# A change to a kernel

A Trainium2 kernel in Tile. Each change is traced through the code before it is run; then its result is given, and at the end why.

## The inputs

From the reference program:

~~~python
D_MODEL = 1024
BATCH = 1
SEQ = 512
DEPTH = 2
DEC_BATCH = 8
DEC_SEQ = 1
PAST_LEN = 4096
PAGE_SIZE = 128
D_PLE = 256
N_CONV_LAYERS = (DEPTH + 1) // 2
N_ATTN_LAYERS = DEPTH // 2
CONV_W = 31
N_HEADS = 16
HEAD_DIM = D_MODEL // N_HEADS
N_KV = 4
HPG = N_HEADS // N_KV
KV_W = N_KV * HEAD_DIM
Q_W = N_HEADS * HEAD_DIM
IN_COLS = Q_W + 6 * KV_W + 3 * N_HEADS
CMP_STRIDE = 16
CMP_LEN = 2 * CMP_STRIDE
CMP_HID = 2 * HEAD_DIM
SLC_BLOCK = 64
N_SELECT = 16
WINDOW = 512
NUM_BUCKETS = 32
MAX_DISTANCE = 128
D_FF = 4 * D_MODEL
EPS = 1e-6
SCALE = HEAD_DIM ** -0.5
WIN_QBLOCK = 128
SEL_QBLOCK = 32
kernel_name = 'hybrid_conformer_nsa_decode_step'
~~~

The reference program's inputs, by name, type and shape:

~~~text
x_prompt: float32 [1, 512, 1024]
x_sample: float32 [8, 1, 1024]
cache_cmp_k: float32 [1, 320, 128, 4, 64]
cache_cmp_v: float32 [1, 320, 128, 4, 64]
cache_slc_k: float32 [1, 320, 128, 4, 64]
cache_slc_v: float32 [1, 320, 128, 4, 64]
state_win_k: float32 [1, 8, 512, 4, 64]
state_win_v: float32 [1, 8, 512, 4, 64]
state_conv: float32 [1, 8, 30, 1024]
page_table: int32 [8, 32]
p_prompt: float32 [2, 1, 512, 256]
p_sample: float32 [2, 8, 1, 256]
rel_table: float32 [32, 16]
norm_mix: float32 [2, 1024]
norm_ffn: float32 [2, 1024]
norm_ple: float32 [2, 1024]
norm_final: float32 [1024]
conv_w1: float32 [1, 1024, 2048]
conv_b1: float32 [1, 2048]
conv_dw: float32 [1, 31, 1024]
conv_dwb: float32 [1, 1024]
conv_ln_g: float32 [1, 1024]
conv_ln_b: float32 [1, 1024]
conv_w2: float32 [1, 1024, 1024]
conv_b2: float32 [1, 1024]
attn_w_in: float32 [1, 1024, 2608]
attn_w_out: float32 [1, 1024, 1024]
cmpk_w1: float32 [1, 2048, 128]
cmpk_pe: float32 [1, 32, 64]
cmpk_w2: float32 [1, 128, 64]
cmpv_w1: float32 [1, 2048, 128]
cmpv_pe: float32 [1, 32, 64]
cmpv_w2: float32 [1, 128, 64]
mlp_up: float32 [2, 1024, 4096]
mlp_down: float32 [2, 4096, 1024]
ple_proj: float32 [2, 256, 1024]
ple_gate: float32 [2, 1024, 1024]
~~~

## The kernel

This version passes the check below. Parts that the changes do not touch are left out, as marked.

~~~python
from contextlib import ExitStack, contextmanager
from itertools import chain
import numpy as np
import concourse.bass as bass
import concourse.tile as tile
from concourse import mybir
from concourse.bass import ds
F32 = mybir.dt.float32
F32R = mybir.dt.float32r
I32 = mybir.dt.int32
AF = mybir.ActivationFunctionType
OP = mybir.AluOpType
AX = mybir.AxisListType
PSUM = bass.MemoryType.PSUM
D = 1024
T = 520
TP = 512
H = 260
NB = 8
EPS = 1e-6
BUCKET_FROM = list(range(17)) + [19, 21, 24, 27, 31, 35, 40, 46, 52, 59, 67, 77, 87, 99, 113]
SLOT = 4160
NEAR = 256
EVAC = 8
CRAW = 3
CHI = 5
class Build:
    def __init__(self, tc, A, O, stage=99):
        self.tc, self.nc, self.A, self.O, self.stage = tc, tc.nc, A, O, stage
        self.second = False
        self.turn = {}
        self.side = []
        self.prio = {"main": 0, "fill": 1 << 20, "late": 1 << 21}
    @contextmanager
    def at(self, name):
        tc = self.tc
        keep, tc.cur_priority = tc.cur_priority, self.prio[name]
        yield
        self.prio[name], tc.cur_priority = tc.cur_priority, keep
    def split(self, hi, lo, src, scale=None):
        nc = self.nc
        if scale is None:
            nc.scalar.copy(hi, src)
            nc.vector.tensor_sub(lo, src, hi.bitcast(F32))
        else:
            nc.scalar.activation(hi, src, AF.Copy, scale=scale)
            nc.vector.scalar_tensor_tensor(lo, src, scale, hi.bitcast(F32), op0=OP.mult, op1=OP.subtract)
    def mm3(self, out, wh, wl, xh, xl, start, stop):
        mm = self.nc.tensor.matmul
        mm(out, wh, xh, start=start, stop=False)
        mm(out, wh, xl, start=False, stop=False)
        mm(out, wl, xh, start=False, stop=stop)
    def units(self, src, n, per=2, first=0):
        u, c = 0, src.shape[2]
        while u < n:
            m = 1 if u < first else min(per, n - u)
            raw = self.wraw.tile([128, per, c], F32, name="wraw")
            load = self.nc.sync.dma_start(raw[:, :m], src[u:u + m].rearrange("u p c -> p u c"))
            if self.side:
                with self.tc.issue_after(load.ins):
                    self.nc.sync.dma_start(*self.side.pop())
            for i in range(m):
                yield raw[:, i]
            u += m
    def wsplit(self, raw):
        h = self.wp.tile([128, 8, 128], F32R, name="wh")
        l = self.wp.tile([128, 8, 128], F32R, name="wl")
        self.split(h, l, raw.rearrange("p (k c) -> p k c", k=8))
        return h, l
    def gemm(self, ps, wh, wl, k0, X, kx, n, start, stop):
        for k in range(n):
            xh, xl = X[(kx + k) // 4]
            kk = (kx + k) % 4
            for hf in range(2):
                s = slice(hf * H, hf * H + H)
                self.mm3(ps[:, hf, :H], wh[:, k0 + k, :], wl[:, k0 + k, :], xh[:, kk, s], xl[:, kk, s],
                         start and k == 0, stop and k == n - 1)
    def slot(self, i, dt, name):
        return self.slots.tile([128, SLOT], dt, name=name, tag=f"s{i}", bufs=1)
    def pair(self, i, name):
        t = self.slot(i, F32R, name)
        return (t[:, :2080].rearrange("p (k t) -> p k t", k=4), t[:, 2080:4160].rearrange("p (k t) -> p k t", k=4))
    def mmps(self):
        return self.ps.tile([128, 2, 512], F32, name="mm", tag="mm", bufs=self.nmm)
    def aux(self):
        return self.ps.tile([128, 512], F32, name="aux", tag="aux", bufs=2)
    def v2(self, t):
        return t.rearrange("p (a b) -> p a b", a=2)
    def tmp(self, name, dt=F32, bufs=2, n=T):
        if self.second:
            i = self.turn[name] = self.turn.get(name, -1) + 1
            k = {"acc": 0, "ta": 2, "tg": 4, "sq": 6, "scale": 7}[name] + i % bufs
            return self.P[1][:, k * T:k * T + T]
        return self.st.tile([128, n], dt, name=name, tag=name, bufs=bufs)
    def sq_add(self, k, src):
        nc = self.nc
        if k == 0:
            self.acc = self.tmp("acc")
            nc.scalar.activation(self.acc, src, AF.Square)
        else:
            q = self.tmp("sq", bufs=1)
            nc.scalar.activation(q, src, AF.Square)
            nc.vector.tensor_add(self.acc, self.acc, q)
    def colsum(self, src):
        ps = self.mmps()
        for hf in range(2):
            self.nc.tensor.matmul(ps[:, hf, :H], self.ones, src[:, hf * H:hf * H + H], start=True, stop=True)
        return ps
    def inv_ms(self, root):
        nc = self.nc
        if self.second:
            ps = [self.aux()[:, :H] for _ in range(2)]
            for hf in range(2):
                nc.tensor.matmul(ps[hf], self.ones, self.acc[:, hf * H:hf * H + H], start=True, stop=True)
        else:
            ps = self.colsum(self.acc)
            ps = [ps[:, hf, :H] for hf in range(2)]
        r = self.tmp("scale", bufs=1)
        for hf in range(2):
            h = r[:, hf * H:hf * H + H]
            nc.vector.tensor_scalar(h, ps[hf], 1.0 / D, EPS, op0=OP.mult, op1=OP.add)
            if root:
                nc.scalar.activation(h, h, AF.Sqrt)
            nc.vector.reciprocal(h, h)
        return r
    def products(self, units, n, X, use, norm=None, first=None):
        if first is None:
            first = 1 if self.second or not norm else 2
        ps = {}
        def product(i):
            wh, wl = self.wsplit(next(units))
            ps[i] = self.mmps()
            self.gemm(ps[i], wh, wl, 0, X, 0, 8, True, True)
# ... lines 134 to 137 left out
        for i in range(n):
            if i >= first:
                product(i)
            use(i, ps.pop(i))
    def run(self):
        tc, nc, A, O = self.tc, self.nc, self.A, self.O
        self.xs = nc.dram_tensor("x_scratch", (128, 8, T), F32, kind="Internal").ap()
        with ExitStack() as ctx:
            pool = lambda n, c=ctx, bufs=1, **kw: c.enter_context(tc.tile_pool(name=n, bufs=bufs, **kw))
            self.const = pool("const")
            self.slots = pool("slots")
            banks = ExitStack()
            self.ps = pool("ps", banks, space=PSUM)
            self.nmm = 3
            right = ExitStack()
            self.wraw = pool("wraw", right, 2, side="right")
            self.wp = pool("wp", right, 2, side="right")
            self.st = pool("st", right, 2, side="right")
            left = ExitStack()
            self.cp = pool("cp", left)
            with self.at("main"):
                self.load_consts()
                self.conv_in()
            with self.at("fill"):
                self.compress_all()
            with self.at("main"):
                self.conv_out()
                self.mlp(0)
                self.ple(0)
            left.close()
            left = ExitStack()
            self.ap = pool("ap", left)
            keys = ExitStack()
            self.kp = pool("kp", keys)
            banks.close()
            banks = ExitStack()
            self.ps = self.pa = pool("ps1", banks, space=PSUM)
            self.nmm = 2
            main = self.at("main")
            main.__enter__()
            self.attn_consts()
            self.attn_in()
            right.close()
            banks.close()
            banks = ExitStack()
            self.pa = pool("pa", banks, space=PSUM)
            right = ExitStack()
            self.ep = pool("ep", right, side="right")
            decode = ExitStack()
            self.dp = pool("dp", decode, side="right")
            self.attn_tiles()
            self.decode_win()
            self.decode_slc()
            self.decode_out()
            decode.close()
            self.wraw = pool("wraw2", right, 2, side="right")
            self.attn_prompt(0)
            keys.close()
            self.wp = pool("wp2", left, 2)
            self.attn_prompt(1)
            banks.close()
            banks = ExitStack()
            self.ps = pool("ps2", banks, space=PSUM)
            self.nmm = 3
            self.second = True
            self.attn_out()
            self.window()
            self.mlp(1)
            self.ple(1)
            self.final()
            main.__exit__(None, None, None)
            right.close()
            left.close()
            banks.close()
    def load_consts(self):
        nc, A, c = self.nc, self.A, self.const
        self.vec = c.tile([128, A["vec"].shape[1]], F32, name="vec")
        nc.sync.dma_start(self.vec, A["vec"])
        self.ptrow = c.tile([128, 256], I32, name="ptrow")
        self.ident = c.tile([128, 128], F32, name="ident")
        self.peb = {}
        self.ones = c.tile([128, 128], F32, name="ones")
        nc.vector.memset(self.ones, 1.0)
        o = 0
        self.V = {}
# ... lines 223 to 225 left out
    def conv_in(self):
        nc, A, O, V = self.nc, self.A, self.O, self.V
        self.x = self.slot(4, F32, "x")[:, :4160].rearrange("p (k t) -> p k t", k=8)
        X = [self.pair(0, "xm0"), self.pair(1, "xm1")]
        units = self.units(A["w_c1"], 16, first=1)
# ... lines 231 to 241 left out
        def norm():
            for k in range(8):
                self.sq_add(k, self.x[:, k])
            self.s = self.inv_ms(True)
            nc.sync.dma_start(self.ident, A["ident"])
        def use(u, ps):
# ... lines 248 to 255 left out
            ub = self.cp.tile([128, 1048], F32, name="u", tag="u", bufs=2)
# ... lines 257 to 268 left out
    def depthwise(self, c, up, ud):
        nc, V = self.nc, self.V
# ... lines 271 to 276 left out
        t = self.cp.tile([128, 512], F32, name="yd", tag="yd")[:, :248]
# ... lines 278 to 285 left out
    def conv_out(self):
        nc, A, V = self.nc, self.A, self.V
        ps = self.colsum(self.sumy)
# ... lines 289 to 295 left out
        Z = [self.pair(3, "z0"), self.pair(0, "z1")]
# ... lines 297 to 303 left out
        self.X = [self.pair(1, "x0"), self.pair(2, "x1")]
        for m, raw in enumerate(self.units(A["w_c2"], 8)):
# ... lines 306 to 309 left out
            nc.vector.scalar_tensor_tensor(self.v2(x), ps[:, :, :H], V["b2"][:, m:m + 1], self.v2(x),
                                           op0=OP.add, op1=OP.add)
            self.x_ready(m, V["nf0"])
    def x_ready(self, m, g):
        xh, xl = self.X[m // 4]
        self.split(xh[:, m % 4], xl[:, m % 4], self.x[:, m], g[:, m:m + 1])
        self.sq_add(m, self.x[:, m])
    def mlp(self, i):
        nc, A, V = self.nc, self.A, self.V
        up = self.units(A[f"w_up{i}"], 32)
        dn = self.units(A[f"w_dn{i}"], 32)
        X = self.X
        hs, xs = (3, 0), (1, 2)
        Hc = {}
        def norm():
            self.s = self.inv_ms(False)
        def do_up(c):
            hh, hl = Hc[c] = self.pair(hs[c % 2], f"h{c % 2}")
            def use(j, ps):
                t = self.tmp("ta")
                nc.vector.tensor_mul(self.v2(t), ps[:, :, :H], self.v2(self.s))
                h = self.tmp("tg")
                nc.vector.scalar_tensor_tensor(self.v2(h), ps[:, :, :H], 0.0, self.v2(t), op0=OP.max, op1=OP.mult)
                self.split(hh[:, j], hl[:, j], h)
            self.products(up, 4, X, use, norm if c == 0 else None)
        def do_down(c):
            for mp in range(4):
                wh, wl = self.wsplit(next(dn))
                for e in range(2):
                    m = 2 * mp + e
                    ps = self.mmps()
                    self.gemm(ps, wh, wl, 4 * e, [Hc[c]], 0, 4, True, True)
                    x = self.x[:, m]
                    nc.vector.tensor_add(self.v2(x), ps[:, :, :H], self.v2(x))
        do_up(0)
        for c in range(6):
            do_up(c + 1)
            do_down(c)
        do_up(7)
        self.X = [self.pair(xs[0], "x0"), self.pair(xs[1], "x1")]
        for m in range(8):
            wh, wl = self.wsplit(next(dn))
            ps = self.mmps()
            self.gemm(ps, wh, wl, 0, [Hc[6], Hc[7]], 0, 8, True, True)
            x = self.x[:, m]
            nc.vector.tensor_add(self.v2(x), ps[:, :, :H], self.v2(x))
            self.x_ready(m, V[f"np{i}"])
    def ple(self, i):
        nc, A, V = self.nc, self.A, self.V
        X = self.X
        ns = (3, 0)
        if i == 0:
            pe = self.cp.tile([128, 2 * T], F32, name="u", tag="u", bufs=2)
            parts = self.craw(F32R)
            parts = parts[:, :2 * T], parts[:, 2 * T:]
        else:
            pe = self.again("kh2", F32, 2 * T)
            parts = self.again("kh3", F32R, 2 * T), self.again("kl1", F32R, 2 * T)
        pe, peh, pel = (t.rearrange("p (k t) -> p k t", k=2) for t in (pe, *parts))
        nc.sync.dma_start(pe, A["p"][i])
        self.split(peh, pel, pe)
        if i == 0:
            self.X = [self.pair(ns[0], "x0"), self.pair(ns[1], "x1")]
        parts = []
        def units():
            for raw in self.units(A[f"w_ple{i}"], 8, per=1):
                if i == 0:
                    wpp = self.cp.tile([128, 512], F32R, name="yd", tag="yd")
                else:
                    wpp = self.ep.tile([128, 512], F32R, name="ptr", tag="ptr", bufs=4)
                wpp = wpp.rearrange("p (k c) -> p k c", k=4)
                self.split(wpp[:, 0:2], wpp[:, 2:4], raw[:, 1024:].rearrange("p (k c) -> p k c", k=2))
                parts.append(wpp)
                yield raw[:, :1024]
        def norm():
            self.s = self.inv_ms(True)
        def use(m, ps):
            t = self.tmp("ta")
            nc.vector.tensor_mul(self.v2(t), ps[:, :, :H], self.v2(self.s))
            nc.scalar.activation(t, t, AF.Sigmoid)
            x = self.x[:, m]
            q = self.tmp("tg")
            pp = self.mmps()
            self.gemm(pp, parts[m][:, 0:2], parts[m][:, 2:4], 0, [(peh, pel)], 0, 2, True, True)
            nc.vector.tensor_mul(self.v2(q), pp[:, :, :H], self.v2(t))
            nc.vector.tensor_add(x, x, q)
            if i == 0:
                self.x_ready(m, V["nm1"])
                nc.sync.dma_start(self.xs[:, m], x)
            else:
                self.sq_add(m, x)
        self.products(units(), 8, X, use, norm, 1 if i == 0 else None)
    def final(self):
        nc, V = self.nc, self.V
        s = self.inv_ms(True)
        for m in range(8):
            y = self.x[:, m]
            nc.vector.scalar_tensor_tensor(y, y, V["nfin"][:, m:m + 1], s, op0=OP.mult, op1=OP.mult)
            nc.sync.dma_start(self.O["y"][:, m], y)
    def compress_weights(self, kv):
        nc, A, V = self.nc, self.A, self.V
        h = self.cp.tile([128, 16, 128], F32R, name="cwh", tag="cwh")
        l = self.cp.tile([128, 16, 128], F32R, name="cwl", tag="cwl")
        ps = self.aux()
# ... lines 414 to 422 left out
        b = self.const.tile([128, 1], F32, name=f"peb{kv}")
# ... lines 424 to 426 left out
    def compress_all(self):
        nc, A = self.nc, self.A
        self.hk = nc.dram_tensor("hk_scratch", (8, 4, 128, 256), F32, kind="Internal").ap()
        self.vc = nc.dram_tensor("vc_scratch", (8, 4, 64, 256), F32, kind="Internal").ap()
        for kv in range(2):
            wh, wl = self.compress_weights(kv)
            for b in range(8):
                prev = None
                for j in (3, 2, 1, 0):
                    prev = self.compress_unit(kv, b, j, wh, wl, prev)
    def craw(self, dt=F32):
        return self.cp.tile([128, 2080], dt, name="craw", tag="craw", bufs=CRAW)
    def compress_unit(self, kv, b, j, wh, wl, prev):
        nc, A = self.nc, self.A
# ... lines 441 to 457 left out
        for mq in range(4):
            hi = self.cp.tile([128, 8, 66], F32R, name="chi", tag="chi", bufs=CHI)
            lo = self.cp.tile([128, 8, 66], F32R, name="clo", tag="clo", bufs=CHI)
# ... lines 461 to 471 left out
        ps = self.aux()
# ... lines 473 to 480 left out
        hs = self.cp.tile([128, 256], F32, name="hs", tag="hs", bufs=3)
# ... lines 482 to 488 left out
        vs = self.cp.tile([128, 256], F32, name="hs", tag="hs", bufs=3)[0:64]
# ... lines 490 to 492 left out
    def raw_ap(self, t, off, dims):
        return bass.AP(tensor=t.tensor, offset=t.offset + off, ap=[t.ap[0]] + dims)
    def again(self, tag, dt, n):
        return self.ap.tile([128, n], dt, name=tag, tag=tag, bufs=1)
    def attn_in(self):
        nc, A, O, V = self.nc, self.A, self.O, self.V
        X = self.X
# ... lines 500 to 502 left out
        self.KH = [key(self.kp.tile([128, 1024], F32R, name=f"kh{g}") if g < 2 else self.again(f"kh{g}", F32R, 2 * T))
                   for g in range(4)]
        self.KL = [key(self.kp.tile([128, 1024], F32R, name="kl0")), key(self.again("kl1", F32R, 2 * T))]
# ... lines 506 to 511 left out
        self.qst = self.ap.tile([128, 8, 2, 32], F32, name="qst")
        nc.gpsimd.memset(self.qst, 0.0)
        self.kn = self.ap.tile([128, 2, 2, 8], F32, name="kn")
        self.vn = self.ap.tile([8, 2, 256], F32, name="vn")
        self.gT = self.ap.tile([128, 4, 48], F32, name="gT")
        self.gd = self.ap.tile([8, 48], F32, name="gd")
        self.kwn = kwn = self.ap.tile([8, 256], F32, name="kwn")
        s = s8 = None
        order = list(range(13)) + [13, 14, 17, 18, 15, 16, 19, 20]
        for n, raw in enumerate(self.units(A["w_in"], 21)):
            m = order[n]
            if n == 9:
                self.decode_cmp()
                self.decode_select()
            wh, wl = self.wsplit(raw)
            ps = self.mmps()
            self.gemm(ps, wh, wl, 0, X, 0, 8, True, True)
            if s is None:
                s = self.inv_ms(True)
                s8 = self.tmp("sq", bufs=1)
                nc.vector.tensor_scalar(s8, s, 0.125, None, op0=OP.mult)
            t = self.tmp("ta")
            nc.vector.tensor_mul(self.v2(t), ps[:, :, :H], self.v2(s8 if 1 <= m <= 8 else s))
            if m == 0:
                nc.scalar.activation(t, t, AF.Sigmoid)
# ... lines 537 to 591 left out
    def attn_consts(self):
        nc, A, d = self.nc, self.A, self.ap
        self.S = {}
        sel = d.tile([128, A["sel"].shape[1]], F32, name="sel")
        nc.sync.dma_start(sel, A["sel"])
        o = 0
        for n, w in SEL:
            self.S[n] = sel[:, o:o + w]
            o += w
        self.w2k = d.tile([128, 256], F32, name="w2k")
        nc.sync.dma_start(self.w2k, A["w2k"])
        s32 = d.tile([32, A["sel32"].shape[1]], F32, name="s32")
        nc.sync.dma_start(s32, A["sel32"])
        self.tblT = s32[:, 0:128]
        self.selB = s32[0:8, 128:256]
        self.negB = s32[0:8, 256:264]
        s4 = self.slot(4, F32, "pbuf0")
        tb, oh, ln = s4[0:33, 0:16], s4[0:33, 1024:1664], s4[0:16, 2048:2688]
        nc.gpsimd.memset(tb, -1e30)
        nc.sync.dma_start(tb[0:32], A["table"])
        nc.sync.dma_start(oh, A["oh_line"])
        self.line = nc.dram_tensor("line_scratch", (16, 640), F32, kind="Internal").ap()
        for c in range(2):
            ps = self.aux()
            nc.tensor.matmul(ps[0:16, :320], tb, oh[:, 320 * c:320 * c + 320], start=True, stop=True)
            nc.vector.tensor_copy(ln[:, 320 * c:320 * c + 320], ps[0:16, :320])
        nc.sync.dma_start(self.line, ln)
        self.B = self.slot(2, F32, "bias")[:, :16 * NEAR].rearrange("p (g h t) -> p g h t", g=4, h=4)
        for g in (0, 1):
            self.load_bias(g)
        self.quarters = [s4[:, 1040 * n:1040 * n + 1040] for n in range(4)]
        self.nq = 0
        self.P = [s4[:, :4096]]
        self.xc = [self.B[:, 2 + kv].rearrange("p h t -> p (h t)").rearrange("p (m g n) -> p m g n", m=8, g=4) for kv in range(2)]
    def load_bias(self, g):
        self.nc.sync.dma_start(self.B[:, g], bass.AP(tensor=self.line.tensor, offset=self.line.offset + 4 * g * 640,
                                                     ap=[[1, 128], [640, 4], [1, NEAR]]))
    def attn_tiles(self):
        self.P.append(self.ep.tile([128, SLOT], F32, name="pbuf1"))
        s0 = self.slot(0, F32, "pieces")
        self.pieces = [s0[:, 2048 * n:2048 * n + 2048] for n in range(2)]
        self.nbig = self.nsub = self.nev = 0
        self.pat = [0, 0]
        self.OT = self.slot(3, F32, "ot")[:, :4160].rearrange("p (k t) -> p k t", k=8)
    def quarter(self):
        self.nq += 1
        return self.quarters[self.nq % 4]
    def dk(self, dt=F32):
        return self.dp.tile([128, 1056], dt, name="dk", tag="dk", bufs=2)
    def big(self):
        self.nbig += 1
        return self.pieces[self.nbig % 2]
    def pt(self):
        return self.pa.tile([128, 512], F32, name="pt", tag="pt", bufs=2)
    def dt(self):
        return self.pa.tile([128, 512], F32, name="dt", tag="dt", bufs=1)
    def db(self):
        return self.pa.tile([128, 512], F32, name="db", tag="db", bufs=1)
    def small(self, n, name, dt=F32, bufs=2):
        return self.dp.tile([128, n], dt, name=name, tag=name, bufs=bufs)
    def attn_prompt_cmp(self):
        nc, A, V = self.nc, self.A, self.V
        self.KC = self.ap.tile([128, 4, 32], F32, name="KC")
        self.VC = self.ap.tile([32, 4, 64], F32, name="VC")
        for kv in range(2):
            x = self.xc[kv]
            w = self.wraw.tile([128, 2, 1024], F32, name="wraw").rearrange("p a (j c) -> p (a j) c", j=8)
            nc.sync.dma_start(w, A["w_k1" if kv == 0 else "w_v1"].rearrange("p (j c) -> p j c", j=16))
            ps = self.aux()
            o = ps[:, 0:128].rearrange("p (g n) -> p g n", g=4)
            for m in range(8):
                nc.tensor.matmul(o, w[:, m], x[:, m], start=m == 0, stop=False)
            for m in range(8):
                nc.tensor.matmul(o[:, :, :31], w[:, 8 + m], x[:, m, :, 1:], start=False, stop=m == 7)
            hs = self.ap.tile([128, 128], F32, name="hsp", tag="hsp", bufs=1)
            nc.scalar.activation(hs, ps[:, 0:128], AF.Silu, bias=self.peb[kv])
            p2 = self.aux()
            if kv == 0:
                nc.tensor.matmul(p2[:, :128], self.w2k[:, :128], hs, start=True, stop=True)
                nc.scalar.copy(self.KC, p2[:, :128].rearrange("p (g n) -> p g n", g=4))
            else:
                for g in range(4):
                    nc.tensor.matmul(p2[0:32, g * 64:g * 64 + 64], hs[:, g * 32:g * 32 + 32], V["w2v"], start=True, stop=True)
                nc.scalar.copy(self.VC, p2[0:32, :256].rearrange("p (g d) -> p g d", g=4))
        for g in (2, 3):
            self.load_bias(g)
    def attn_prompt(self, gp):
        for hp in range(2):
            for i in (3, 0, 2, 1):
                self.attn_unit(gp, i, hp)
    def probs(self, nk):
        n, at = self.pat
        if at + 2 * nk > 4096:
            n, at = 1 - n, 0
        self.pat = [n, at + 2 * nk]
        return self.P[n][:, at:at + 2 * nk].rearrange("p (s t) -> p s t", s=2)
    def attn_unit(self, gp, i, hp):
        nc = self.nc
        nk, nv = 128 * (i + 1), 8 * i + 7
        near = min(nk, NEAR)
        self.nsub += 1
        st = self.ep.tile([128, 32], F32, name="st", tag="st", bufs=3)
        mx = st[:, 0:12].rearrange("p (n b) -> p n b", b=3)
        sm = st[:, 16:28].rearrange("p (n b) -> p n b", b=3)
        Pc = self.ep.tile([128, 128], F32, name="pc", tag="pc", bufs=3).rearrange("p (n c) -> p n c", n=4)
        heads = [(2 * gp + e, 2 * hp + h) for e in range(2) for h in range(2)]
        sbank = lambda: self.pa.tile([128, 512], F32, name="s", tag="s", bufs=3)
        q = lambda g, h: self.QS[g][:, h, 128 * i:128 * i + 128]
        lo = lambda g: slice(64 * (g % 2), 64 * (g % 2) + 64)
        gt = self.gT[:, i].rearrange("p (b g h) -> p g h b", b=3, g=4)[:, 2 * gp:2 * gp + 2, 2 * hp:2 * hp + 2]
        def norm(b0, b1):
            v = sm[:, :, b0:b1]
            nc.vector.tensor_scalar(v, v, 1e-30, None, op0=OP.max)
            nc.vector.reciprocal(v, v)
            v = v.rearrange("p (e h) b -> p e h b", e=2)
            nc.vector.tensor_mul(v, v, gt[:, :, :, b0:b1])
        def compressed():
            C = sbank()[:, :128].rearrange("p (n c) -> p n c", n=4)
            for n, (g, h) in enumerate(heads):
                nc.tensor.matmul(C[:, n], q(g, h).bitcast(F32), self.KC[:, g], start=True, stop=True)
            Bc = self.B[:, 2 * gp:2 * gp + 2, 2 * hp:2 * hp + 2]
            pe = lambda t, a, b: t[:, :, a:b].rearrange("p (e h) c -> p e h c", e=2)
            far = max(0, (128 * i + 96 - NEAR) // 16 + 1)
            if far:
                nc.vector.tensor_add(pe(Pc, 0, far), pe(C, 0, far), Bc[:, :, :, NEAR - 1:NEAR].to_broadcast([128, 2, 2, far]))
            b = self.raw_ap(Bc, 128 * i + 96 - 16 * far, [[4 * NEAR, 2], [NEAR, 2], [-16, nv - far]])
            nc.vector.tensor_add(pe(Pc, far, nv), pe(C, far, nv), b)
            nc.vector.tensor_reduce(mx[:, :, 0], Pc[:, :, :nv], axis=AX.X, op=OP.max)
            if i == 0:
                nc.vector.tensor_scalar(mx[:, :, 0], mx[:, :, 0], -1e20, None, op0=OP.max)
            nc.vector.tensor_sub(Pc[:, :, :nv], Pc[:, :, :nv], mx[:, :, 0:1].to_broadcast([128, 4, nv]))
            nc.scalar.activation(Pc[:, :, :nv], Pc[:, :, :nv], AF.Exp)
            nc.vector.tensor_reduce(sm[:, :, 0], Pc[:, :, :nv], axis=AX.X, op=OP.add)
            norm(0, 1)
            nc.vector.tensor_mul(Pc[:, :, :nv], Pc[:, :, :nv], sm[:, :, 0:1].to_broadcast([128, 4, nv]))
        compressed()
        P = []
        for n, (g, h) in enumerate(heads):
            P.append(self.probs(nk))
            if i < 2:
                s = sbank()[:, :2 * nk].rearrange("p (s t) -> p s t", s=2)
                S = [s[:, 0], s[:, 1]]
                nc.tensor.matmul(s, q(g, h), self.KH[g][:, :, :nk], start=True, stop=False)
                nc.tensor.matmul(s, q(g, h)[lo(g)], self.KL[gp][lo(g), :, :nk], start=False, stop=True)
            else:
                S = [sbank()[:, :nk] for _ in range(2)]
# ... lines 738 to 753 left out
        for n in range(4):
            for sw in range(2):
                nc.vector.tensor_scalar(P[n][:, sw], P[n][:, sw], sm[:, n, 1 + sw:2 + sw], None, op0=OP.mult)
        O = self.pa.tile([128, 512], F32, name="o", tag="o", bufs=1)
        steps = [(-1, 0)] + [(sw, j) for sw in range(2) for j in range(i + 1)]
        for c, (sw, j) in enumerate(steps):
            k = 128 if sw >= 0 else nv
            pt = self.pt()
            for n in range(4):
                src = P[n][:, sw, 128 * j:128 * j + 128] if sw >= 0 else Pc[:, n, :nv]
                nc.tensor.transpose(pt[:k, 128 * n:128 * n + 128], src, self.ident)
            t = self.ep.tile([128, 512], F32, name="ptr", tag="ptr", bufs=4)
            if self.nev % EVAC == EVAC - 1:
                nc.vector.tensor_copy(t[:k], pt[:k])
            else:
# ... lines 769 to 776 left out
    def decode_cmp(self):
        nc, A, V, S = self.nc, self.A, self.V, self.S
        qd2 = self.ap.tile([128, 2, 4, 32], F32, name="qd2")
        qv = self.qst.rearrange("p (q e) a c -> p e a q c", e=2)
        nc.vector.tensor_add(qd2, qv[:, 0], qv[:, 1])
        self.qd2 = qd2.rearrange("p a q c -> p a (q c)")
        qall = self.ap.tile([128, 128], F32, name="qall")
        nc.vector.tensor_add(qall, self.qd2[:, 0], self.qd2[:, 1])
        pw = self.dt()
        nc.tensor.matmul(pw[:, :128], self.w2k[:, 128:], qall, start=True, stop=True)
        wst = self.wst
        nc.gpsimd.memset(wst, 0.0)
        for q in range(4):
            nc.vector.tensor_copy(self.raw_ap(wst, q * 256, [[144, 2], [36, 4], [1, 4]]),
                                  pw[:, q * 32:q * 32 + 32].rearrange("p (e g h) -> p e g h", e=2, g=4))
        oh = self.quarter()
        nc.sync.dma_start(oh[0:32, :256], A["oh_cmp"])
        ps = self.db()
        nc.tensor.matmul(ps[:, :256], self.tblT, oh[0:32, :256], start=True, stop=False)
        for j in range(4):
            for e in range(2):
                hk = self.quarter()[:, :1024].rearrange("p (q c) -> p q c", q=4)
                nc.sync.dma_start(hk, self.hk.rearrange("(q e) j p c -> e j p q c", e=2)[e, j])
                for g in range(4):
                    for q in range(4):
                        nc.tensor.matmul(ps[32 * q:32 * q + 32, 64 * j:64 * j + 64], wst[:, 4 * (2 * q + e) + g],
                                         hk[:, q, 64 * g:64 * g + 64], start=False, stop=j == 3 and e == 1 and g == 3,
                                         tile_position=(0, 32 * q))
        self.pcm = self.ap.tile([128, 256], F32, name="pcm")
        nc.gpsimd.memset(self.pcm[:, 255:256], 0.0)
        pg = self.dt()
        nc.tensor.matmul(pg[:, :48], self.selB, self.gd, start=True, stop=True)
        gm = self.ap.tile([128, 48], F32, name="gm").rearrange("p (a c) -> p a c", a=3)
        nc.vector.tensor_mul(gm, pg[:, :48].rearrange("p (a c) -> p a c", a=3),
                             S["ghmask"][:, None, :].to_broadcast([128, 3, 16]))
        self.gdec = self.ap.tile([128, 3], F32, name="gdec")
        nc.vector.tensor_reduce(self.gdec, gm, axis=AX.X, op=OP.add)
        st = self.ap.tile([128, 4], F32, name="dst")
        nc.vector.tensor_reduce(st[:, 0:1], ps[:, :255], axis=AX.X, op=OP.max, negate=True)
        nc.scalar.activation(self.pcm[:, :255], ps[:, :255], AF.Exp, bias=st[:, 0:1], accum_out=st[:, 1:2])
        nc.vector.tensor_scalar(st[:, 1:2], st[:, 1:2], 1e-30, None, op0=OP.max)
        nc.vector.reciprocal(st[:, 1:2], st[:, 1:2])
        nc.vector.tensor_scalar(self.pcm, self.pcm, st[:, 1:2], None, op0=OP.mult)
    def decode_select(self):
        nc, A, S = self.nc, self.A, self.S
        E, scratch = self.quarter(), self.quarter()
        used = [0]
        def d(n, name):
            used[0] += n
            return scratch[:, used[0] - n:used[0]]
        ps = self.dt()
# ... lines 828 to 844 left out
        before = self.quarter()[:, :1024].rearrange("p (a b) -> p a b", a=16)
        nc.sync.dma_start(before, A["before"].rearrange("p (a b) -> p a b", a=16))
        G = self.quarter()[:, :1024].rearrange("p (a b) -> p a b", a=16)
        scb = sc[:, None, :].to_broadcast([128, 16, 64])
        owb = own[:, :, None].to_broadcast([128, 16, 64])
        E = E[:, :1024].rearrange("p (a b) -> p a b", a=16)
# ... lines 851 to 863 left out
        self.p62 = self.ap.tile([128, 16], F32, name="is62")
# ... lines 865 to 867 left out
        ptq = self.ap.tile([128, 8], I32, name="ptq")
# ... lines 869 to 871 left out
        R = d(16, "R")
# ... lines 873 to 881 left out
        self.idk = self.ap.tile([128, 64], I32, name="idk")
# ... lines 883 to 887 left out
        self.idv = self.ap.tile([128, 32], I32, name="idv")
# ... lines 889 to 897 left out
    def gather_k(self, s0, n):
        t = self.big()[:, :1024 * n].rearrange("p (q s c) -> p q s c", q=4, s=n)
        for s in range(n):
            for q in range(4):
                self.nc.gpsimd.indirect_dma_start(
                    out=t[:, q, s], out_offset=None, in_=self.A["slc_k"],
                    in_offset=bass.IndirectOffsetOnAxis(ap=self.idk[:, 16 * q + s0 + s:16 * q + s0 + s + 1], axis=0))
        return t.rearrange("p q s (c t) -> p q s c t", c=4)
    def gather_v(self, k):
        t = self.big().rearrange("p (q c) -> p q c", q=4)
        for q in range(4):
            self.nc.gpsimd.indirect_dma_start(
                out=t[:, q], out_offset=None, in_=self.A["slc_v"],
                in_offset=bass.IndirectOffsetOnAxis(ap=self.idv[:, 8 * q + k:8 * q + k + 1], axis=0))
        return t.rearrange("p q (c d) -> p q c d", c=8)
    def new_keys(self, out, sw, stop):
        mm = self.nc.tensor.matmul
        mm(out, self.selB, self.negB, start=False, stop=False)
        for gp in range(2):
            mm(out, self.qd2[:, gp], self.kn[:, sw, gp], start=False, stop=stop and gp == 1)
    def finish_softmax(self, P, st, gate):
        nc = self.nc
        nc.vector.tensor_add(st[:, 0:1], st[:, 0:1], st[:, 1:2])
        nc.vector.tensor_scalar(st[:, 0:1], st[:, 0:1], 1e-30, None, op0=OP.max)
        nc.vector.reciprocal(st[:, 0:1], st[:, 0:1])
        nc.vector.tensor_mul(st[:, 0:1], st[:, 0:1], self.gdec[:, gate:gate + 1])
        nc.vector.tensor_scalar(P, P, st[:, 0:1], None, op0=OP.mult)
    def decode_win(self):
        nc, A = self.nc, self.A
        oh = self.dk()
        nc.sync.dma_start(oh[0:32, :520], A["oh_win"])
        ps = self.db()
        p2 = self.dt()
# ... lines 931 to 942 left out
        st = self.small(4, "dst")
# ... lines 944 to 949 left out
    def decode_slc(self):
        nc, A = self.nc, self.A
# ... lines 952 to 961 left out
        P = self.pslc
        st = self.small(4, "dst")
# ... lines 964 to 986 left out
    def decode_out(self):
        nc, A, S = self.nc, self.A, self.S
        Pc = self.pcm
        nc.vector.tensor_scalar(Pc, self.pcm, self.gdec[:, 0:1], None, op0=OP.mult)
        O = self.db()
        first = [True] * 4
        def pv(pt, k, q, v, last=False):
            nc.tensor.matmul(O[32 * q:32 * q + 32], pt[:k, 32 * q:32 * q + 32], v, start=first[q], stop=last,
                             tile_position=(0, 32 * q))
            first[q] = False
        def transposed(srcs):
            ps = self.dt()
            t = self.small(512, "ob", bufs=3)
            k = srcs[0].shape[-1] if len(srcs[0].shape) == 2 else 128
            for n, s in enumerate(srcs):
                nc.tensor.transpose(ps[:k, 128 * n:128 * n + 128], s, self.ident)
            w = 128 * len(srcs)
            nc.vector.tensor_copy(t[:k, :w], ps[:k, :w])
            return t[:k].rearrange("p (n c) -> p n c", n=4)
# ... lines 1006 to 1022 left out
        P = self.pslc[:, :1024].rearrange("p (s t c) -> p c s t", s=16, c=8)
# ... lines 1024 to 1030 left out
        m = self.dp.tile([128, 8, 64], F32, name="om", tag="os", bufs=1)
# ... lines 1032 to 1034 left out
        nc.vector.tensor_copy(o[:, 64:128], o[:, 0:64])
        ps = self.dt()
        nc.tensor.transpose(ps[:, :128], o, self.ident)
        for gp in range(2):
            for e in range(2):
                r = slice(64 * e, 64 * e + 64)
                src = ps[r, :128].rearrange("p (b g h) -> p g h b", b=8, g=4)[:, 2 * gp + e]
                nc.vector.tensor_copy(self.OT[r, 4 * gp:4 * gp + 4, TP:T], src)
    def attn_out(self):
        nc, A, V, O = self.nc, self.A, self.V, self.O
        OT = []
        for gp in range(2):
            t = self.again(f"q{gp}", F32R, SLOT)
            OT.append((t[:, :2080].rearrange("p (k t) -> p k t", k=4), t[:, 2080:].rearrange("p (k t) -> p k t", k=4)))
            for k in range(4):
                self.split(OT[gp][0][:, k], OT[gp][1][:, k], self.OT[:, 4 * gp + k])
        units = self.units(A["w_out"], 8, first=2)
        weights = [self.wsplit(next(units)) for _ in range(2)]
        self.x = self.slot(4, F32, "x")[:, :4160].rearrange("p (k t) -> p k t", k=8)
        self.X = [self.pair(1, "x0"), self.pair(2, "x1")]
        for m in range(8):
            nc.sync.dma_start(self.x[:, m], self.xs[:, m])
        for m in range(8):
            wh, wl = weights[m] if m < 2 else self.wsplit(next(units))
            ps = self.mmps()
            self.gemm(ps, wh, wl, 0, OT, 0, 8, True, True)
            x = self.x[:, m]
            nc.vector.tensor_add(self.v2(x), ps[:, :, :H], self.v2(x))
            self.x_ready(m, V["nf1"])
    def window(self):
        nc, A, O = self.nc, self.A, self.O
        for kv in range(2):
            new = self.kwn if kv == 0 else self.vn[:, 1]
            nc.sync.dma_start(O["win"][kv][:, 511], new)
            for b in range(8):
                self.side.append((O["win"][kv][b, :511].rearrange("(a r) c -> a (r c)", a=7),
                                  A["win_nat"][kv][b, 1:].rearrange("(a r) c -> a (r c)", a=7)))
SEL = [("selPG", 128), ("selK", 128), ("sel62", 128), ("maskE", 128), ("selV", 32), ("maskQ", 4), ("slots", 16), ("keep", 16),
       ("forced", 16), ("jrow", 16), ("d16", 1), ("t8", 1), ("blk", 8), ("ghmask", 16)]
def bucket_of(dist):
    b = np.searchsorted(np.array(BUCKET_FROM), np.maximum(dist, 0), side="right") - 1
    return b
def onehot(dist, rows=32):
    dist = np.asarray(dist)
    o = np.zeros((rows, dist.size), np.float32)
    o[bucket_of(dist), np.arange(dist.size)] = 1
    return o
def constants():
    C = {}
    u = np.arange(640) - 127
    line = onehot(u, 33)
    line[:, u < 0] = 0
    line[32, u < 0] = 1
    C["oh_line"] = line
    n = np.arange(256)
    c = onehot(4096 - (16 * n + 31))
    c[:, 255] = 0
    C["oh_cmp"] = c
    C["oh_win"] = onehot(np.concatenate([512 - np.arange(512), np.zeros(8, int)]))
    t = np.arange(64)
    far = np.full(64, 4000)
    C["oh_slc"] = np.concatenate([onehot(np.concatenate([far] * 14 + [64 - t, np.zeros(8, int)])),
                                  onehot(128 - t) - onehot(far)], axis=1)
    p = np.arange(128)
    bgh_b, bgh_g, bgh_h = p // 16, p // 4 % 4, p % 4
    j_q, j_b, j_g = p // 32, p // 4 % 8, p % 4
    k_e, k_g, k_d = p // 64, p // 16 % 4, p % 16
    f = lambda a: np.asarray(a, np.float32)
    S = {}
    S["selPG"] = f((bgh_b[:, None] == j_b) & (bgh_g[:, None] == j_g))
    S["selK"] = f((j_g[:, None] == k_g) & (j_b[:, None] % 2 == k_e))
    S["sel62"] = f((j_q[:, None] == 3) & (j_b[:, None] == bgh_b) & (j_g[:, None] == bgh_g))
    S["maskE"] = f(k_e[:, None] == bgh_b % 2)
    S["selV"] = f((p % 32)[:, None] == np.arange(32))
    S["maskQ"] = f((j_b // 2)[:, None] == np.arange(4))
    S["slots"] = f(np.tile(np.arange(16), (128, 1)))
    j = 16 * j_q[:, None] + np.arange(16)
    S["keep"] = f((j != 0) & (j != 63))
    S["forced"] = f(np.where(j == 0, 13, np.where(j == 63, 14, 0)))
    S["jrow"] = f(j % 2 * 4 + j_g[:, None])
    S["d16"] = f(k_d[:, None])
    S["t8"] = f((p % 8)[:, None])
    S["blk"] = f((bgh_b % 2 * 4 + bgh_g)[:, None] == np.arange(8))
    S["ghmask"] = f((p % 16)[:, None] == np.arange(16))
    C["sel"] = np.concatenate([S[n] for n, _ in SEL], axis=1)
    C["before"] = f(np.arange(64)[None, None] < j[:, :, None]).reshape(128, 1024)
    g = np.zeros((128, 2, 4, 128), np.float32)
    for a in range(2):
        for c in range(4):
            g[:, a, c] = (2 * a + p[:, None] // 64 == k_g) & (p[:, None] % 64 == 16 * c + k_d)
    C["selG"] = g.reshape(128, 1024)
    return C
VEC = [("nm0", 8), ("nm1", 8), ("nf0", 8), ("nf1", 8), ("np0", 8), ("np1", 8), ("nfin", 8),
       ("b1", 16), ("dw", 248), ("dwb", 8), ("lng", 8), ("lnb", 8), ("b2", 8), ("pe", 32), ("w2v", 64), ("pidx", 1)]
def col(v):
    return np.asarray(v).reshape(-1, 128).T
def wtiles(w, cols=None):
    k, m = w.shape
    return np.ascontiguousarray(w.reshape(k // 128, 128, m // 128, 128).transpose(2, 1, 0, 3).reshape(m // 128, 128, -1))
def pack(I):
    I = {k: np.asarray(v) for k, v in I.items()}
    P = {}
# ... lines 1137 to 1167 left out
    kv = w[:, 1024:2560].reshape(1024, 6, 2, 128)
    pick = lambda n: kv[:, n].reshape(1024, 256)
    P["w_in"] = wtiles(np.concatenate([gates, q, pick(0), pick(1), pick(2), pick(4), pick(3), pick(5)], axis=1))
    P["w_out"] = wtiles(I["attn_w_out"][0].reshape(2, 2, 4, 64, 1024).transpose(0, 2, 1, 3, 4).reshape(1024, 1024))
    P["w2k"] = np.concatenate([np.tile(I["cmpk_w2"][0], (1, 2)), np.tile(I["cmpk_w2"][0].T, (2, 1))], axis=1)
    P["table"] = I["rel_table"]
    C = constants()
    s32 = np.zeros((32, 264), np.float32)
    s32[:, :128] = np.tile(I["rel_table"], (1, 8))
# ... lines 1177 to 1189 left out
OUTS = {"y": (128, 8, T), "conv_p": (8, 128, 30), "conv_s": (8, 128, 8, 30), "kv": (6, 2, 128, T), "win": (2, 8, 512, 256)}
def unpack(R):
    y = R["y"].transpose(1, 0, 2).reshape(1024, T).T
    kv = R["kv"].reshape(6, 256, T).transpose(0, 2, 1).reshape(6, T, 4, 64)
    rows = lambda n: np.ascontiguousarray(kv[n, :TP])[None, None]
    new = lambda n: np.ascontiguousarray(kv[n, TP:])[None, :, None]
    conv_p = R["conv_p"].reshape(1024, 30).T[None, None]
    conv_s = R["conv_s"].transpose(2, 3, 0, 1).reshape(1, 8, 30, 1024)
    win = R["win"].reshape(2, 1, 8, 512, 4, 64)
    out = (y[None, :TP], y[TP:, None], rows(0), rows(1), rows(2), rows(3), rows(4), rows(5), conv_p,
           new(0), new(1), new(2), new(3), win[0], win[1], conv_s)
    return tuple(np.ascontiguousarray(o) for o in out)
def kernel(**inputs):
    import concourse.bacc as bacc
    from concourse.bass_utils import run_bass_kernel_spmd
    nc = bacc.Bacc("TRN2", target_bir_lowering=False, num_devices=1)
    arrays = pack(inputs)
    A = {n: nc.dram_tensor(n, a.shape, mybir.dt.from_np(a.dtype), kind="ExternalInput").ap() for n, a in arrays.items()}
    O = {n: nc.dram_tensor("out_" + n, s, F32, kind="ExternalOutput").ap() for n, s in OUTS.items()}
    with tile.TileContext(nc, schedule_with_timeline_sim=True) as tc:
        Build(tc, A, O).run()
    r = run_bass_kernel_spmd(nc, [arrays], core_ids=[0])
    return unpack({n: r.results[0]["out_" + n] for n in OUTS})
~~~

## The check

Each version is built for the chip and then run in the instruction-level simulator with its race detector on. The run must end, and the outputs must be finite and agree with the reference within bounds. A version can fail by a data race, a semaphore race, a deadlock, NaN or inf, wrong values, a read of memory that it has not written, or a refusal by the build. The simulator fills memory that was never written with NaN and refuses most reads of bytes that still belong to an earlier tile. Tile gives a tile its slot at its first write; tiles of one tag take their slots in the order in which the code first writes them, while other ready work may be reordered; a deadlock over slots is found when the kernel is built.

## Change 1, to the kernel above

~~~diff
--- before.py
+++ after.py
@@ -1,5 +1,5 @@
 from contextlib import ExitStack, contextmanager
-from itertools import chain
+from itertools import chain, cycle
 import numpy as np
 import concourse.bass as bass
 import concourse.tile as tile
@@ -81,7 +81,10 @@
         t = self.slot(i, F32R, name)
         return (t[:, :2080].rearrange("p (k t) -> p k t", k=4), t[:, 2080:4160].rearrange("p (k t) -> p k t", k=4))
     def mmps(self):
-        return self.ps.tile([128, 2, 512], F32, name="mm", tag="mm", bufs=self.nmm)
+        self.turn["mm"] = n = (self.turn.get("mm", -1) + 1) % 3
+        if n == 2 and self.third:
+            return self.third.tile([128, 2, 512], F32, name="mm3", tag="mm3", bufs=1)
+        return self.ps.tile([128, 2, 512], F32, name="mm", tag="mm", bufs=2)
     def aux(self):
         return self.ps.tile([128, 512], F32, name="aux", tag="aux", bufs=2)
     def v2(self, t):
@@ -146,9 +149,9 @@
             pool = lambda n, c=ctx, bufs=1, **kw: c.enter_context(tc.tile_pool(name=n, bufs=bufs, **kw))
             self.const = pool("const")
             self.slots = pool("slots")
-            banks = ExitStack()
+            banks, extra = ExitStack(), ExitStack()
             self.ps = pool("ps", banks, space=PSUM)
-            self.nmm = 3
+            self.third = pool("ps3", extra, space=PSUM)
             right = ExitStack()
             self.wraw = pool("wraw", right, 2, side="right")
             self.wp = pool("wp", right, 2, side="right")
@@ -169,15 +172,15 @@
             self.ap = pool("ap", left)
             keys = ExitStack()
             self.kp = pool("kp", keys)
-            banks.close()
-            banks = ExitStack()
-            self.ps = self.pa = pool("ps1", banks, space=PSUM)
-            self.nmm = 2
+            extra.close()
+            self.third = None
+            self.pa = pool("psd", extra, space=PSUM)
             main = self.at("main")
             main.__enter__()
             self.attn_consts()
             self.attn_in()
             right.close()
+            extra.close()
             banks.close()
             banks = ExitStack()
             self.pa = pool("pa", banks, space=PSUM)
@@ -197,8 +200,8 @@
             self.attn_prompt(1)
             banks.close()
             banks = ExitStack()
-            self.ps = pool("ps2", banks, space=PSUM)
-            self.nmm = 3
+            self.ps = self.third = pool("ps2", banks, space=PSUM)
+            self.turn["mm"] = -1
             self.second = True
             self.attn_out()
             self.window()
@@ -523,6 +526,8 @@
             if n == 9:
                 self.decode_cmp()
                 self.decode_select()
+            if n == 18:
+                self.attn_first()
             wh, wl = self.wsplit(raw)
             ps = self.mmps()
             self.gemm(ps, wh, wl, 0, X, 0, 8, True, True)
@@ -621,6 +626,7 @@
             self.load_bias(g)
         self.quarters = [s4[:, 1040 * n:1040 * n + 1040] for n in range(4)]
         self.nq = 0
+        self.pat = [0, 0]
         self.P = [s4[:, :4096]]
         self.xc = [self.B[:, 2 + kv].rearrange("p h t -> p (h t)").rearrange("p (m g n) -> p m g n", m=8, g=4) for kv in range(2)]
     def load_bias(self, g):
@@ -630,8 +636,7 @@
         self.P.append(self.ep.tile([128, SLOT], F32, name="pbuf1"))
         s0 = self.slot(0, F32, "pieces")
         self.pieces = [s0[:, 2048 * n:2048 * n + 2048] for n in range(2)]
-        self.nbig = self.nsub = self.nev = 0
-        self.pat = [0, 0]
+        self.nbig = self.nev = 0
         self.OT = self.slot(3, F32, "ot")[:, :4160].rearrange("p (k t) -> p k t", k=8)
     def quarter(self):
         self.nq += 1
@@ -651,7 +656,7 @@
         return self.dp.tile([128, n], dt, name=name, tag=name, bufs=bufs)
     def attn_prompt_cmp(self):
         nc, A, V = self.nc, self.A, self.V
-        self.KC = self.ap.tile([128, 4, 32], F32, name="KC")
+        self.KC = [self.ap.tile([128, 4, 32], F32R, name=f"KC{n}") for n in range(2)]
         self.VC = self.ap.tile([32, 4, 64], F32, name="VC")
         for kv in range(2):
             x = self.xc[kv]
@@ -668,7 +673,7 @@
             p2 = self.aux()
             if kv == 0:
                 nc.tensor.matmul(p2[:, :128], self.w2k[:, :128], hs, start=True, stop=True)
-                nc.scalar.copy(self.KC, p2[:, :128].rearrange("p (g n) -> p g n", g=4))
+                self.split(*self.KC, p2[:, :128].rearrange("p (g n) -> p g n", g=4))
             else:
                 for g in range(4):
                     nc.tensor.matmul(p2[0:32, g * 64:g * 64 + 64], hs[:, g * 32:g * 32 + 32], V["w2v"], start=True, stop=True)
@@ -678,24 +683,31 @@
     def attn_prompt(self, gp):
         for hp in range(2):
             for i in (3, 0, 2, 1):
-                self.attn_unit(gp, i, hp)
+                if (gp, hp, i) == (0, 0, 3):
+                    unit = self.first_unit
+                else:
+                    unit = self.attn_unit(gp, i, hp, lambda: self.pa.tile([128, 512], F32, name="s", tag="s", bufs=3), self.ep, 3)
+                for _ in unit:
+                    pass
+    def attn_first(self):
+        banks = cycle([self.dt, self.db])
+        self.first_unit = self.attn_unit(0, 3, 0, lambda: next(banks)(), self.ap, 1)
+        next(self.first_unit)
     def probs(self, nk):
         n, at = self.pat
         if at + 2 * nk > 4096:
             n, at = 1 - n, 0
         self.pat = [n, at + 2 * nk]
         return self.P[n][:, at:at + 2 * nk].rearrange("p (s t) -> p s t", s=2)
-    def attn_unit(self, gp, i, hp):
+    def attn_unit(self, gp, i, hp, sbank, pool, bufs):
         nc = self.nc
         nk, nv = 128 * (i + 1), 8 * i + 7
         near = min(nk, NEAR)
-        self.nsub += 1
-        st = self.ep.tile([128, 32], F32, name="st", tag="st", bufs=3)
+        st = pool.tile([128, 32], F32, name="st", tag="st", bufs=bufs)
         mx = st[:, 0:12].rearrange("p (n b) -> p n b", b=3)
         sm = st[:, 16:28].rearrange("p (n b) -> p n b", b=3)
-        Pc = self.ep.tile([128, 128], F32, name="pc", tag="pc", bufs=3).rearrange("p (n c) -> p n c", n=4)
+        Pc = pool.tile([128, 128], F32, name="pc", tag="pc", bufs=bufs).rearrange("p (n c) -> p n c", n=4)
         heads = [(2 * gp + e, 2 * hp + h) for e in range(2) for h in range(2)]
-        sbank = lambda: self.pa.tile([128, 512], F32, name="s", tag="s", bufs=3)
         q = lambda g, h: self.QS[g][:, h, 128 * i:128 * i + 128]
         lo = lambda g: slice(64 * (g % 2), 64 * (g % 2) + 64)
         gt = self.gT[:, i].rearrange("p (b g h) -> p g h b", b=3, g=4)[:, 2 * gp:2 * gp + 2, 2 * hp:2 * hp + 2]
@@ -708,7 +720,8 @@
         def compressed():
             C = sbank()[:, :128].rearrange("p (n c) -> p n c", n=4)
             for n, (g, h) in enumerate(heads):
-                nc.tensor.matmul(C[:, n], q(g, h).bitcast(F32), self.KC[:, g], start=True, stop=True)
+                nc.tensor.matmul(C[:, n], q(g, h), self.KC[0][:, g], start=True, stop=False)
+                nc.tensor.matmul(C[:, n], q(g, h)[lo(g)], self.KC[1][lo(g), g], start=False, stop=True)
             Bc = self.B[:, 2 * gp:2 * gp + 2, 2 * hp:2 * hp + 2]
             pe = lambda t, a, b: t[:, :, a:b].rearrange("p (e h) c -> p e h c", e=2)
             far = max(0, (128 * i + 96 - NEAR) // 16 + 1)
@@ -754,6 +767,7 @@
         for n in range(4):
             for sw in range(2):
                 nc.vector.tensor_scalar(P[n][:, sw], P[n][:, sw], sm[:, n, 1 + sw:2 + sw], None, op0=OP.mult)
+        yield
         O = self.pa.tile([128, 512], F32, name="o", tag="o", bufs=1)
         steps = [(-1, 0)] + [(sw, j) for sw in range(2) for j in range(i + 1)]
         for c, (sw, j) in enumerate(steps):
~~~

### Trace

1. The hunks, in order.
- Import of `cycle`.
- `mmps`: tag `mm` gets `bufs=2`; every third call takes tag `mm3` from `self.third` when that is set.
- `run`: new PSUM pool `ps3` on stack `extra`; `ps` stays open through `attn_in`; `psd` replaces `ps1` as `self.pa`; `extra.close()` before `banks.close()`; `ps2` serves as both `self.ps` and `self.third`.
- `attn_in`: `self.attn_first()` at `n == 18`.
- `self.pat = [0, 0]` moves from `attn_tiles` to `attn_consts`; `nsub` goes.
- `attn_prompt_cmp`: `KC` becomes two F32R tiles written by `split` from `p2`.
- `attn_prompt`, `attn_first`, `attn_unit`: the unit becomes a generator; the first part of unit (gp 0, i 3, hp 0) is traced inside `attn_in`, with `st` and `Pc` from `self.ap` and score banks from `dt`/`db`.
- `compressed`: one fp32 matmul per head becomes two F32R matmuls in one group.

2. PSUM banks. A `[128, 2, 512]` fp32 tile is 4096 bytes a partition, two banks.
- Layer 0: `mm` 2×2 + `aux` 2 + `mm3` 2 = 8 of 8.
- `attn_in`: `ps` keeps 6; `psd` holds `dt` 1 + `db` 1 = 8, after `extra.close()` frees `ps3`.
- Prompt phase: `pt` 2 + `dt` 1 + `db` 1 + `s` 3 + `o` 1 = 8. `O` is allocated after the `yield`, when `self.pa` is pool `pa`.
- Last phase: `mm` 4 + `mm3` 2 + `aux` 2 = 8.
`ps3` and `psd` open after `ps` and close before it. All four sums fit.

3. Can the fixed rotation of `mmps` deadlock? Calls run mm, mm, mm3, mm, mm, mm3. Call 3 needs the slot of call 0 or 1, call 4 the other, call 5 that of call 2. Each call thus needs at worst the release of the call three before it, the depth of the old `bufs=3`. In `ple(0)`: product 0 is call k, `colsum` k+1, `pp` k+2, product 1 k+3, which waits for product 0's reader `tensor_mul(self.v2(t), ps...)`; that needs only calls k and k+1. In `attn_in` two slots remain, held by the product and `colsum`. No cycle forms.

4. Does `probs` reach `self.P[1]` before `attn_tiles` appends it? With `nk` = 512 each head takes 1024 columns: `at` = 0, 1024, 2048, 3072, and 3072 + 1024 = 4096 is not above 4096. All four stay in `self.P[0]`, and `pat` ends at [0, 4096]. The next unit (i = 0) switches to `P[1]`, which exists by then.

5. Is `P[0]` overwritten between the two parts? It is `s4[:, :4096]`, the same tile as `self.quarters`. The printed users of `quarter()` are `decode_cmp` and `decode_select`, traced at `n == 9`; the probabilities are written at `n == 18` into the same tile, so the tile's access history orders them after those reads. `decode_win` uses `dk()`, `gather_k` and `gather_v` use `big()`; parts of the decode functions are left out. Units i = 0, 2 of hp 0 take 1024 + 3072 columns of `P[1]`, then i = 1 returns to `P[0]`, traced after the first unit's transposes. Slot 4 is next retaken in `attn_out`.

6. Are the inputs written by `n == 18`? `order` gives m = 0..12 at n = 0..12, then 13, 14, 17, 18, 15 at n = 13..17, and 16, 19, 20 at n = 18, 19, 20. By `pack`, n = 0 is gates, 1..8 q, 9-10 `pick(0)`, 11-12 `pick(1)`, 13-14 `pick(2)`, 15-16 `pick(4)`, 17-18 `pick(3)`, 19-20 `pick(5)`. `KH[g]` carries two branches (`[:, :, :nk]`), and `pick(2)` and `pick(4)` are the two remaining even-numbered, key-side picks. Each pick is two tiles of 128 columns, so groups 0-1 are m = 13 and 17, groups 2-3 are m = 14 and 18. The first unit has gp = 0, heads in g = 0, 1, and needs m = 13 (n = 13) and m = 17 (n = 15). So `n == 18` comes after both. Values m = 15, 19 are needed only after the `yield`. `gT` comes from m = 0, `B[:, 0:2]` from `load_bias` in `attn_consts`. The writes of `QS`, `KH`, `KL` and the call of `attn_prompt_cmp` are left out; its inputs `xc` belong to m = 9..12, complete at n = 12.

7. One-slot score banks. `cycle([self.dt, self.db])` gives `C` = dt, then for i = 3 two banks a head: db, dt for head 0, and again db, dt for heads 1..3. Head 0's dt waits for the two `tensor_add` reads of `C`, which need nothing later. Head 1's banks wait for head 0's readers; those lines are left out. In the prompt phase three `s` slots serve eight banks, so readers cannot wait on all four heads' banks; readers inside the per-head loop release both. Earlier `dt` and `db` tiles from `n == 9` have their printed readers in `decode_cmp`.

8. Four groups in one bank of `C`. The Trainium skill, PSUM — Partial Sum Buffer, states that `first_mm` clears the written-bits of the whole bank on the quadrants written, leaves the data, and that matmuls complete in program order. Head 0: `start=True` writes columns 0..31, the second matmul adds. Head 1's `start=True` clears the bits, but head 0 is already closed by `stop=True`, and its data stays. Heads 2 and 3 follow alike, so no two groups are open together. The second matmul reads both operands at partitions `lo(g)`, 0..63 or 64..127, a legal row position. The same page forbids different row tiles writing one bank at once; here each 64-row matmul stands between 128-row matmuls that occupy all rows, so no two disjoint row tiles are neighbours.

9. Values of `C`. `w2k[:, :128]` is `np.tile(cmpk_w2, (1, 2))`, so `p2` holds the key twice, on partitions 0..63 and 64..127. The first matmul contracts both halves of `q(g, h)` with `KC[0]`, giving (hi + lo)·k_hi. The second adds one half times k_lo. `KL[gp][lo(g)]` is paired with `q(g, h)[lo(g)]` in the printed score matmul, which marks `lo(g)` as the half to multiply a low key part. `KC[1]` has all 128 partitions written by `tensor_sub`. The dropped term lo·lo is the one `mm3` drops.

10. `split` from PSUM. `nc.scalar.copy(hi, src)` reads `p2`; `nc.vector.tensor_sub(lo, src, hi.bitcast(F32))` reads `p2` and `hi`, so it depends on the copy and the two engines never share the bank. One PSUM input only, outputs in SBUF.

11. SBUF growth in `ap`: a second `KC` 512 bytes, `st` 128, `pc` 512, 1152 a partition. The total cannot be formed. `st` and `Pc` of the first unit have single tiles in `ap`, open until the end.

12. Weighing. No printed line gives a certain fault. The riskiest new access is the early read of `KH`/`KL` at `n == 18`, closed by `order`, which places m = 13 and 17 before it. Remaining risks are SBUF space and the bank release in the unprinted part of `attn_unit`. The forecast is a pass.

Verdict before the run: it passes the check (chance of passing: 62 in 100).

### Result

The version failed with a data race.

~~~text
PsumBankConflict: PSUM bank conflict (core 0): PE WRITE(dt_16487) and the earlier PE WRITE(dt_16487) both use PSUM bank 6, partitions 0-31, and nothing orders them: the earlier instruction is PE instruction #9005 and engine PE is only synchronized with PE instructions through #8952. PSUM collision: two Tensor Engine matmuls from different row tiles (stationary operands at SBUF partitions 0 and 64, tiling mode 64x128) write the same PSUM bank quadrant (partitions 0-127 and 0-127) without ordering. The PE array runs different row tiles of one tiling mode concurrently; on trn2 this is NRT error 1004 (PSUM_COLLISION) at 4 or more fp32 columns per matmul and silently wrong sums at 1-2 columns.
Prior Instruction I-16491 :  PE Matmult out=[dt.float32@dt_16487_set+32:[[512, 128], [1, 32]]] in=[dt.float32r@KC1_16100_set:[[128, 64], [1, 32]], dt.float32r@q0_15042_set+896:[[4160, 64], [1, 128]]] start_tensor_calc=False stop_tensor_calc=True tile_size=(64, 128) tile_position=(0, 0) 
Current Instruction I-16493 :  PE Matmult out=[dt.float32@dt_16487_set+64:[[512, 128], [1, 32]]] in=[dt.float32r@KC1_16100_set+8224:[[128, 64], [1, 32]], dt.float32r@q0_15042_set+268672:[[4160, 64], [1, 128]]] start_tensor_calc=False stop_tensor_calc=True tile_size=(64, 128) tile_position=(64, 0) 
~~~

## Trying a fix

The message names two `KC1` matmuls writing bank 6 through one `dt` tile. I-16491, at `+32`, is head 1 (g = 0): tile position (0, 0). I-16493, at `+64`, is head 2 (g = 1): `+8224` is 64·128 + 32, so it starts at partition 64. The prior instruction is PE #9005; the PE is synchronized only through #8952. The full-row matmul that step 8 relies on lies between them in program order but does not synchronize the row tiles. The added line with `q(g, h)[lo(g)]` set this off.

A repair must keep different row tiles out of `C`. Contracting all 128 rows does so for every unit. It adds the low query times the low key, which the original fp32 product also contained; other heads' score banks are separate tiles.

~~~diff
--- before.py
+++ after.py
@@ -722,5 +722,5 @@
             for n, (g, h) in enumerate(heads):
                 nc.tensor.matmul(C[:, n], q(g, h), self.KC[0][:, g], start=True, stop=False)
-                nc.tensor.matmul(C[:, n], q(g, h)[lo(g)], self.KC[1][lo(g), g], start=False, stop=True)
+                nc.tensor.matmul(C[:, n], q(g, h), self.KC[1][:, g], start=False, stop=True)
             Bc = self.B[:, 2 * gp:2 * gp + 2, 2 * hp:2 * hp + 2]
             pe = lambda t, a, b: t[:, :, a:b].rearrange("p (e h) c -> p e h c", e=2)
~~~

Every write to `C` now occupies all rows, so queue order suffices. `split` fills `KC[1]` on all 128 partitions and `p2` holds the key twice; the two products sum to full query times full key. No tile, bank or slot is added, and the build already fitted. The risk is a fault the early stop hid, in the left-out score lines or the second half of the first unit. A pass is likely. Chance of passing: 83 in 100.

The patched version passed the check.

The run confirms that full-row products close the conflict and keep the values within bounds; the patched version was not run on a chip. It cures the fault and gives up only the 64-row second matmul, keeping both F32R key parts. The writes of `QS` are left out, so what the two halves of the query hold is inferred from the printed score matmuls. "A repair must keep different row tiles out of `C`" is too strong: a real wait between the row tiles would also do. No other printed place needs mending.

## Why change 1 failed

The Trainium skill, PSUM — Partial Sum Buffer, has the rule: different row tiles must not write one bank at once, and software must synchronise them. Before the change one 128-row fp32 matmul per head wrote `C`, so it held no row tile. On a chip an overlap at 32 columns gives error 1004; whether the intervening full-array matmul would prevent the overlap was not run.

The trace in hindsight. Step 8 reached the place and closed it wrongly: "each 64-row matmul stands between 128-row matmuls that occupy all rows, so no two disjoint row tiles are neighbours." It took program order, with a full-array matmul in between, for the synchronisation that the page it cited asks of software. Listing `lo(g)` over `heads` gives start rows 0, 0, 64, 64 in the single tile `C`.

Step 12 then ranked the early read of `KH`/`KL` as the riskiest access and left this one out. Its statement that no printed line gives a certain fault is false: both matmul lines in `compressed` are printed in the change. Step 9 held the key to the repair: `p2` carries the key twice, so `KC[1]` can be contracted over all rows.

To carry over. When a change adds matmuls whose operands are partition slices, list the start partition of each one that writes a given PSUM tile. Two different row tiles of one tiling mode that write the same PSUM bank quadrant need a real wait or an explicit drain between them, or separate banks; a full-array matmul between them is not to be counted as one. Where the operands are filled on all rows and the sum allows it, contracting all rows removes the row tiles.
